# Transformer block with parallel latent and forgetting attention, gated and projected

A Trainium2 kernel in Tile, and a series of changes to it. Each change is traced through the code, then its result is given.

The first phase normalises the token tiles, transposes them on the tensor engine into the high and low halves `uTh` and `uTl`, and multiplies them by small weight columns `wsh` and `wsl` into the `psm` tiles. The attention phase then walks pairs of heads for both branches: float32r matmuls form scores, a running minimum and `AF.Exp` form the softmax, and DMA transposes place the probabilities for the value matmuls. The last phase gates both branches, merges them and applies the output projection and a post norm. Matmuls accumulate in single PSUM banks, the vector and scalar engines evacuate the results, and GpSimd takes some of the splits between SBUF tiles. Tensor-engine order is the code order under `manual_schedule`, instructions passed to `pin`, that is to `tc.keep_in_program_order`, keep code order, and everything else is ordered by tracked data dependencies, tile slots and `issue_after` edges.

## The inputs

The reference program's inputs, by name, type and shape:

~~~text
x: float32 [1, 512, 1024]
meta_tokens: float32 [16, 1024]
pre_norm_g: float32 [1, 1024]
w_in: float32 [1, 1024, 7600]
fox_forget_b: float32 [1, 16]
mla_q_norm_g: float32 [1, 256]
mla_kv_norm_g: float32 [1, 128]
w_uq: float32 [1, 256, 1536]
w_ukv: float32 [1, 128, 2048]
w_br_mla: float32 [1, 1024, 1024]
w_br_fox: float32 [1, 1024, 1024]
w_out: float32 [1, 1024, 1024]
post_norm_g: float32 [1, 1024]
~~~

## The kernel

This version passes the check below. Parts that the changes do not touch are left out, as marked.

~~~python
import math
from contextlib import ExitStack, nullcontext
import numpy as np
import concourse.bass as bass
import concourse.tile as tile
from concourse import mybir
from concourse.masks import make_identity
from concourse._compat import with_exitstack
F32 = mybir.dt.float32
F32R = mybir.dt.float32r
F16 = mybir.dt.float16
BF16 = mybir.dt.bfloat16
I32 = mybir.dt.int32
AF = mybir.ActivationFunctionType
ALU = mybir.AluOpType
AX = mybir.AxisListType
PSUM = bass.MemoryType.PSUM
DRAM = bass.MemoryType.DRAM
D = 1024
S = 512
META = 16
L = S + META
NH = 16
KD = D // 128
EPS = 1e-6
R_Q = 256
R_KV = 128
NOPE = 64
ROPE = 32
HD = 64
THETA = 10000.0
O_CQ, O_ZM, O_FQ, O_FK, O_FV, O_F, O_ZF, O_GA, O_GB = 0, 416, 1440, 2464, 3488, 4512, 4528, 5552, 6576
NSM = R_Q + R_KV + ROPE + NH
SC_MLA = 1.0 / math.sqrt(NOPE + ROPE)
SC_FOX = 1.0 / math.sqrt(HD)
NEG = -1.0e30
PSCALE = 512.0
GRP = ((0, 1, 2), (3,))
SF_STEP = 272
PN_STEP = 5
HALF = 272
ROW = 64
def f32(ap):
    return ap.bitcast(F32)
@with_exitstack
def block_kernel(ctx: ExitStack, tc: tile.TileContext, x, meta_tokens, pre_norm_g, w_in, fox_forget_b,
# ... lines 47 to 56 left out
    const = ctx.enter_context(tc.tile_pool(name="const", bufs=1))
    dram = ctx.enter_context(tc.tile_pool(name="dram", bufs=1, space=DRAM))
    ident = const.tile([128, 128], F32, tag="ident", name="ident")
    make_identity(nc, ident)
    eps_t = const.tile([128, 32], F32, tag="eps", name="eps_t")
    nc.gpsimd.memset(eps_t[:, 0:1], EPS)
    nc.gpsimd.memset(eps_t[:, 1:2], 4.0 * EPS)
    uT0 = [const.tile([128, KD, ROW + L - META], F32R, tag=n, name=n) for n in ("uTh", "uTl")]
    uTh, uTl = (t[:, :, ROW - META :] for t in uT0)
    padp = ctx.enter_context(tc.tile_pool(name="padp", bufs=1, side="right"))
    pad = padp.tile([128, 56], F32, tag="pad", name="pad")
    c_dram = dram.tile([2, NH, L], F32, tag="cdram", name="c_dram")
    qpe_dram = dram.tile([NH, 2, 2, 16, S], F32, tag="qpedram", name="qpe_dram")
    wp = ctx.enter_context(tc.tile_pool(name="wp", bufs=3))
    uid = [0]
    written, sums_out = [False], []
    behind, through, first_t, exps, halved, lowered = [], [], [], [], {}, {}
    def dma(out, src, start=None):
        with tc.issue_after(sums_out[1]) if written[0] and len(sums_out) == 2 else nullcontext():
            ins = (start or nc.sync.dma_start)(out=out, in_=src)
        if written[0]:
            tc.keep_in_program_order(ins)
        return ins.ins
    def mm(*a, **k):
        nc.tensor.matmul(*a, **k)
    def tps(*a):
        nc.tensor.transpose(*a)
    def split_lo(eng, lo, src, hi):
        return eng.tensor_tensor(out=lo, in0=src, in1=f32(hi), op=ALU.subtract)
    def wload(srcs):
        uid[0] += 1
        u = uid[0]
        raw = wp.tile([128, 1024], F32, tag="wraw", name=f"wraw{u}")
# ... lines 90 to 102 left out
    def wsplit(ld):
        u, raw, parts, n = ld
        wh, wl = (wp.tile([128, 1024], F32R, tag=t, name=f"{t}{u}") for t in ("wh", "wl"))
        with tc.issue_after(behind[0]) if behind else nullcontext():
            nc.scalar.copy(wh[:, :n], raw[:, :n])
        split_lo(low[0], wl[:, :n], raw[:, :n], wh[:, :n])
        return [(wh[:, o : o + w], wl[:, o : o + w]) for o, w in parts]
    def wunit(srcs):
        return wsplit(wload(srcs))
    def weights(srcs, wrap):
        st = {}
        def load():
            if "l" not in st:
                st["l"] = wload(srcs())
        def get():
            load()
            return wrap(wsplit(st["l"]))
        get.load = load
        return get
    def by_k(part, nk):
        h, l = (t.rearrange("p (k f) -> p k f", k=nk) for t in part)
        return (lambda k: h[:, k, :]), (lambda k: l[:, k, :])
    def passes(ps, wh, wl, ah, al, nk, sl):
        n = 0
        for k in range(nk):
            for w, a in ((wh, ah), (wh, al), (wl, ah)):
                mm(ps, w(k), a(k)[:, sl], start=(n == 0), stop=(n == 3 * nk - 1))
                n += 1
    thp = ctx.enter_context(tc.tile_pool(name="thp", bufs=5, side="right"))
    cctx = ExitStack()
    cqk = cctx.enter_context(tc.tile_pool(name="cqk", bufs=1))
    cTh = cqk.tile([128, 3, L], F32R, tag="cTh", name="cTh")
    cTl = cqk.tile([128, 3, L], F32R, tag="cTl", name="cTl")
    accp = ctx.enter_context(tc.tile_pool(name="accp", bufs=3, space=PSUM))
    def acc(name):
        return accp.tile([128, 512], F32, tag="acc", name=name)
    ths = {}
    def unit(name, getw, act, nk, sls, done):
        st = {}
        out = []
        def prep():
            if "w" not in st:
                st["w"] = getw()
            return True
        for i, sl in enumerate(sls):
            n = sl.stop - sl.start
            for k in range(nk):
                def fn(i=i, sl=sl, k=k, n=n):
                    if "b" not in st:
                        st["b"] = prep()
# ... lines 153 to 167 left out
    REAL = [slice(META, L)]
    ALLT = [slice(0, HALF), slice(HALF, L)]
    def u_act(k):
        return uTh[:, k, :], uTl[:, k, :]
    def cq_act(k):
        return cTh[:, k, :], cTl[:, k, :]
    def ckv_act(k):
        return cTh[:, 2, :], cTl[:, 2, :]
    def win_w(off, i):
        return weights(lambda: [win[:, :, off + 128 * i : off + 128 * i + 128]], lambda w: by_k(w[0], KD))
    def run(steps):
        for _, fn in steps:
            fn()
    fctx = ExitStack()
    hlp = fctx.enter_context(tc.tile_pool(name="hlp", bufs=2))
    fx = fctx.enter_context(tc.tile_pool(name="fx", bufs=1))
    CT = fx.tile([128, L], F32R, tag="CT", name="CT")
    ONE = fx.tile([128, 128], F32R, tag="ONE", name="ONE")
    KP = [fx.tile([128, L], F32R, tag=n, name=n) for n in ("KPH", "KPL")]
    nc.vector.memset(f32(CT), 0.0)
    nc.vector.memset(f32(ONE), 0.0)
    for h in range(2):
        nc.vector.memset(f32(ONE[64 * h : 64 * h + 2, :]), 1.0)
    nc.gpsimd.memset(f32(KP[1]), 0.0)
    hls = {}
    def hl_done(key, n, w):
        def done(i, ps):
            if i == 0:
                hls[key] = hlp.tile([128, 2, n], F32R, tag=f"hl{key[0]}", name="hl" + "".join(map(str, key)))
            hl = hls[key]
            o = w * i
            w_ = min(w, n - o)
            with tc.high_priority(offset=30):
                halved[key, i] = nc.scalar.copy(hl[:, 0, o : o + w_], ps).ins
                lowered[key, i] = split_lo(nc.vector, hl[:, 1, o : o + w_], ps, hl[:, 0, o : o + w_]).ins
        return done
    def q_fox(pr):
        return unit(f"fq{pr}", win_w(O_FQ, pr), u_act, KD, REAL, hl_done(("q", 1, pr), S, S))
    def k_fox(pr):
        halves = hl_done(("k", 1, pr), L, HALF)
        def done(i, ps):
            halves(i, ps)
            if pr and i:
                for h in range(2):
                    with tc.issue_after(first_t[0]) if pr == 1 else nullcontext():
                        dma(f32(CT[64 * h : 64 * h + 2, :]), c_dram[:, 2 * pr + h, :])
        return unit(f"fk{pr}", win_w(O_FK, pr), u_act, KD, ALLT, done)
    lctx = ExitStack()
    with ExitStack() as ph:
        pa = ph.enter_context(tc.tile_pool(name="pa", bufs=2))
        pa1 = ph.enter_context(tc.tile_pool(name="pa1", bufs=1))
        pal = lctx.enter_context(tc.tile_pool(name="pal", bufs=1, side="right"))
        ppt = ph.enter_context(tc.tile_pool(name="ppt", bufs=2, space=PSUM))
        pps = ph.enter_context(tc.tile_pool(name="pps", bufs=2, space=PSUM, side="right"))
        warm = pa1.tile([1, 16], F32, tag="warm", name="warm")
        nc.scalar.activation(warm[:, 0:1], eps_t[0:1, 0:1], AF.Sqrt)
        hts = {}
        halves = (slice(0, 512), slice(512, D))
        def load_h(t):
            pool, tag = (wp, "wraw") if t < 3 else (pa, "ht")
            hts[t] = pool.tile([128, D], F32, tag=tag, name=f"ht{t}")
            if t == 0:
                for sl in halves:
                    nc.sync.dma_start(hts[t][:, sl], x2[0:128, sl])
            elif t < 4:
                nc.sync.dma_start(hts[t], x2[128 * t : 128 * t + 128])
            else:
                nc.sync.dma_start(hts[t][0:META], meta_tokens)
        load_h(0)
        g8 = pa1.tile([KD, 128], F32, tag="g8", name="g8")
        nc.sync.dma_start(g8, pre_norm_g[0].rearrange("(k p) -> k p", p=128))
        gcol = pa1.tile([128, KD], F32, tag="gcol", name="gcol")
        load_h(1)
        wsh = pa1.tile([128, KD, NSM], F32R, tag="wsh", name="wsh")
        wsl = pa1.tile([128, KD, NSM], F32R, tag="wsl", name="wsl")
        wsr = []
        nsm0 = NSM - NH
        for c in range(4):
            r = pa.tile([128, 2, NSM], F32, tag="wsr", name=f"wsr{c}", bufs=4)
            nc.sync.dma_start(r[:, :, 0:nsm0], win[:, 2 * c : 2 * c + 2, 0:nsm0])
            nc.sync.dma_start(r[:, :, nsm0:], win[:, 2 * c : 2 * c + 2, O_F : O_F + NH])
            wsr.append(r)
        def small_hi(c, copy):
            return copy(wsh[:, 2 * c : 2 * c + 2, :], wsr[c])
        def small_lo(c, eng):
            cs = slice(2 * c, 2 * c + 2)
            return eng.tensor_tensor(out=wsl[:, cs, :], in0=wsr[c], in1=f32(wsh[:, cs, :]), op=ALU.subtract)
        for t in (2, 4, 3):
            load_h(t)
        gq = pa1.tile([128, R_Q + R_KV], F32, tag="gq", name="gq")
        nc.sync.dma_start(gq[:, 0:R_Q], mla_q_norm_g[0:1].broadcast_to([128, R_Q]))
        nc.sync.dma_start(gq[:, R_Q:], mla_kv_norm_g[0:1].broadcast_to([128, R_KV]))
        rt = pa1.tile([128, 5, 4, 16], F32, tag="rt", name="rt")
        nc.sync.dma_start(rt, rope_tok)
        fb = pa1.tile([NH, 1], F32, tag="fb", name="fb")
        nc.sync.dma_start(fb, fox_forget_b.rearrange("a h -> h a"))
        fa = pal.tile([NH, 3, L], F32, tag="fa", name="fa")
        nc.gpsimd.memset(fa[:, 2], 0.0)
        fT = pal.tile([NH, L], F32, tag="fT", name="fT")
        def rstd(dst, ss, n, epsc, rows, pin=lambda ins: ins):
            pin(nc.scalar.activation(dst, ss, AF.Sqrt, bias=eps_t[:rows, epsc : epsc + 1], scale=1.0 / n))
            pin(nc.vector.reciprocal(dst, dst))
        hns, sts, pts0, squared = {}, {}, {}, {}
        def squares(t, pin):
            rows = 128 if t < 4 else META
            ht = hts[t]
            hn = hns[t] = pa.tile([128, D], F32, tag="hn", name=f"hn{t}", bufs=3)
            st1 = sts[t] = pa.tile([128, 16], F32, tag="st1", name=f"st1_{t}")
            if t == 0:
                for i, sl in enumerate(halves):
                    pin(nc.scalar.activation(hn[:, sl], ht[:, sl], AF.Square, accum_out=st1[:, 2 + i : 3 + i]))
                pin(nc.vector.tensor_scalar(out=st1[:, 0:1], in0=st1[:, 2:3], scalar1=1.0 / D, scalar2=EPS, op0=ALU.mult,
                                            op1=ALU.add))
                pin(nc.scalar.activation(st1[:, 1:2], st1[:, 3:4], AF.Sqrt, bias=st1[:, 0:1], scale=1.0 / D))
                pin(nc.vector.reciprocal(st1[:, 1:2], st1[:, 1:2]))
            else:
                pin(nc.scalar.activation(hn[:rows], ht[:rows], AF.Square, accum_out=st1[:rows, 0:1]))
                rstd(st1[:rows, 1:2], st1[:rows, 0:1], D, 0, rows, pin)
        def scaled(t, pin):
            rows = 128 if t < 4 else META
            for sl in halves if t == 0 else [slice(0, D)]:
                pin(nc.vector.tensor_scalar(out=hns[t][:rows, sl], in0=hts[t][:rows, sl], scalar1=sts[t][:rows, 1:2],
                                            scalar2=None, op0=ALU.mult))
        def turn(t):
            rows = 128 if t < 4 else META
            for half in range(2):
                pt = acc(f"pt{t}_{half}").rearrange("p (a b) -> p a b", a=4) if t in (1, 4) else \
                    ppt.tile([128, 4, 128], F32, tag="pt", name=f"pt{t}_{half}")
                pts0[t, half] = pt
                for kk in range(4):
                    k = 4 * half + kk
                    tps(pt[:, kk, :rows], hns[t][:rows, 128 * k : 128 * k + 128], ident[:rows, :rows])
        def turned(t, lo, ks, pin):
            rows, d0 = (128, META + 128 * t) if t < 4 else (META, 0)
            for k in ks:
                src = pts0[t, k // 4][:, k % 4, :rows]
                hi, gk = uTh[:, k, d0 : d0 + rows], gcol[:, k : k + 1]
                if lo:
                    pin(nc.vector.scalar_tensor_tensor(out=uTl[:, k, d0 : d0 + rows], in0=src, scalar=gk, in1=f32(hi),
                                                       op0=ALU.mult, op1=ALU.subtract))
                else:
                    pin(nc.scalar.activation(hi, src, AF.Copy, scale=gk))
        def turned_all(t):
            rows, d0 = (128, META + 128 * t) if t < 4 else (META, 0)
            for half in range(2):
                um = pa.tile([128, 4, 16], F32, tag="um", name=f"um{t}_{half}")
                ks, ts = slice(4 * half, 4 * half + 4), slice(d0, d0 + rows)
                nc.vector.tensor_tensor(out=um, in0=pts0[t, half][:, :, :rows], op=ALU.mult,
                                        in1=gcol[:, ks].unsqueeze(2).broadcast_to([128, 4, rows]))
                nc.scalar.copy(uTh[:, ks, ts], um)
                split_lo(nc.vector, uTl[:, ks, ts], um, uTh[:, ks, ts])
        psms = {}
        def small(t, which, ks=range(KD)):
            d0, q0 = (META + 128 * t, 0) if t < 4 else (0, R_Q)
            if t not in psms:
                psms[t] = acc("psm4")[:, 0:NSM] if t == 4 else pps.tile([128, NSM], F32, tag="psm", name=f"psm{t}")
            ts = slice(d0, d0 + 128)
            for k in ks:
                for q, (u, w) in enumerate(((uTh, wsh), (uTl, wsh), (uTh, wsl))):
                    if q in which:
                        mm(psms[t][:, q0:], u[:, k, ts], w[:, k, q0:], start=(k == 0 and q == 0),
                           stop=(k == KD - 1 and q == 2))
        def back(t):
            rows, d0, q0 = (128, META + 128 * t, 0) if t < 4 else (META, 0, R_Q)
            psm = psms[t]
            sm = pa.tile([128, NSM], F32, tag="sm", name=f"sm{t}")
            st2 = pa.tile([128, 16], F32, tag="st2", name=f"st2_{t}")
# ... lines 335 to 339 left out
            tm = pa.tile([128, 2, 2, 16], F32, tag="tm", name=f"tm{t}")
            for i in range(2):
                for cs in range(2):
                    nc.vector.tensor_tensor(out=tm[:rows, i, cs], in0=psm[:rows, k0 + 16 * i : k0 + 16 * i + 16],
                                            in1=rt[:rows, t, 2 * i + cs], op=ALU.mult)
            nc.vector.tensor_tensor(out=sm[:rows, k0 : k0 + 32].rearrange("p (a b) -> p a b", a=2), in0=tm[:rows, 0],
                                    in1=tm[:rows, 1], op=ALU.add)
            rstd(st2[:rows, 2 + both[0][2] : 4], st2[:rows, both[0][2] : 2], 1, 0, rows)
            nc.scalar.copy(sm[:rows, k0 + 32 :], psm[:rows, k0 + 32 :])
            for a, b, i in both:
                nc.vector.scalar_tensor_tensor(out=sm[:rows, a:b], in0=psm[:rows, a:b], scalar=st2[:rows, 2 + i : 3 + i],
                                               in1=gq[:rows, a:b], op0=ALU.mult, op1=ALU.mult)
            return sm
        def latent(t, sm):
            rows, d0, q0 = (128, META + 128 * t, 0) if t < 4 else (META, 0, R_Q)
            k0 = R_Q + R_KV
            pc = pps.tile([128, 4, 128], F32, tag="pc", name=f"pc{t}", bufs=1)
            i0 = q0 // 128
            for i in range(i0, 3):
                tps(pc[:, i, :rows], sm[:rows, 128 * i : 128 * i + 128], ident[:rows, :rows])
            tps(pc[0 : ROPE + NH, 3, :rows], sm[:rows, k0:NSM], ident[:rows, :rows])
            ds = slice(d0, d0 + rows)
            with tc.high_priority(offset=60):
                nc.scalar.copy(cTh[:, i0:3, ds], pc[:, i0:3, :rows])
                nc.scalar.copy(KP[0][0:ROPE, ds], pc[0:ROPE, 3, :rows])
                nc.scalar.activation(fT[:, ds], pc[ROPE : ROPE + NH, 3, :rows], AF.Identity, bias=fb)
                split_lo(nc.vector, cTl[:, i0:3, ds], pc[:, i0:3, :rows], cTh[:, i0:3, ds])
                split_lo(nc.vector, KP[1][0:ROPE, ds], pc[0:ROPE, 3, :rows], KP[0][0:ROPE, ds])
        order = tc.manual_schedule(engines={mybir.EngineType.PE})
        ph.enter_context(order)
        pin = tc.keep_in_program_order
        free = lambda ins: ins
        spun = acc("spun")
        for _ in range(10):
            mm(spun, ONE, CT[:, 0:512], start=True, stop=True)
        gps = ppt.tile([128, 4, 128], F32, tag="pt", name="gps")
        tps(gps[:, 0, 0:KD], g8, ident[0:KD, 0:KD])
        squares(0, pin)
        scaled(0, pin)
        pin(nc.vector.tensor_copy(gcol, gps[:, 0, 0:KD]))
        turn(0)
        for _ in range(4):
            mm(spun, ONE, CT[:, 0:512], start=True, stop=True)
        squares(1, pin)
        scaled(1, pin)
        for c in range(3):
            pin(small_hi(c, nc.gpsimd.tensor_copy))
        turned(0, 0, range(KD), pin)
        small(0, (0,), range(2))
        turn(1)
        turned(0, 1, range(KD), pin)
        pin(small_lo(0, nc.gpsimd))
        turned(1, 0, range(KD), pin)
        turned(1, 1, range(KD), pin)
        pin(small_hi(3, nc.scalar.copy))
        small(0, (1,), range(2))
        small(0, (0, 1), range(2, 6))
        small(1, (0, 1), range(6))
        small(0, (0, 1), range(6, KD))
        small(1, (0, 1), range(6, KD))
        for c in (1, 2, 3):
            pin(small_lo(c, nc.vector))
        squares(2, pin)
        scaled(2, pin)
# ... lines 404 to 406 left out
        scaled(3, pin)
        small(0, (2,))
        sms = {0: back(0)}
        turn(2)
        turn(4)
        small(1, (2,))
        turned_all(4)
        turned(2, 0, range(KD), free)
        turned(2, 1, range(KD), free)
        sms[1] = back(1)
        three, first_half, second_half = (0, 1, 2), range(KD // 2), range(KD // 2, KD)
        small(4, three)
        sms[4] = back(4)
        latent(0, sms[0])
        turn(3)
        turned(3, 0, range(KD), free)
        turned(3, 1, range(KD), free)
        small(2, three, first_half)
        latent(1, sms[1])
        small(2, three, second_half)
# ... lines 427 to 444 left out
        ch = pal.tile([NH, 2, L], F32R, tag="ch", name="ch")
# ... lines 446 to 450 left out
        for i in range(2):
            for h in range(2):
                nc.sync.dma_start(f32(CT[64 * h + i : 64 * h + i + 1, :]), f32(ch[h : h + 1, i]))
        for i in range(2):
            sums_out.append(nc.sync.dma_start(c_dram[i], f32(ch[:, i])).ins)
    gctx = ctx.enter_context(ExitStack())
    PAIRED = [i + 4 * j for i in range(4) for j in range(2)]
    gates = [(i, 1) for i in range(KD)] + [(i, 0) for i in PAIRED]
    def gate_unit():
        i, br = gates.pop(0)
        def done(_, ps):
            ths[i, br] = thp.tile([128, S], F32, tag="th", name=f"th{i}{br}")
            nc.scalar.activation(ths[i, br], ps, AF.Tanh, scale=0.5)
        return unit(f"pg{i}{br}", win_w((O_GA, O_GB)[br], i), u_act, KD, REAL, done)
    with ExitStack() as att:
        att.enter_context(tc.manual_schedule(engines={mybir.EngineType.PE}))
        ac = att.enter_context(tc.tile_pool(name="ac", bufs=1))
        aw = att.enter_context(tc.tile_pool(name="aw", bufs=2))
        stp = att.enter_context(tc.tile_pool(name="stp", bufs=4, space=PSUM))
        ovp = att.enter_context(tc.tile_pool(name="ovp", bufs=1, space=PSUM))
        QP = ac.tile([128, S], F32R, tag="QP", name="QP")
        maskt = ac.tile([128, L + 16], BF16, tag="maskt", name="maskt")
        nc.gpsimd.memset(maskt, 0.0)
        nc.gpsimd.affine_select(out=maskt[:, 400:L], in_=maskt[:, 400:L], pattern=[[-1, 128]], base=0,
                                channel_multiplier=1, compare_op=ALU.is_ge, fill=NEG)
        pn = [ac.tile([128, 2, n, 128], F16, tag=f"pn{g}", name=f"pn{g}") for g, n in enumerate((17, 9))]
        pts = [ac.tile([128, 9, 512], F16, tag=f"pt{h}", name=f"pt{h}") for h in range(2)]
        vh = ac.tile([128, 9, 128], F16, tag="vh", name="vh")
        vps = [ac.tile([128, 9, 128], F16, tag=f"vp{s}", name=f"vp{s}") for s in range(2)]
        nc.gpsimd.memset(vh[:, 0], 0.0)
        for b in range(4):
            nc.gpsimd.memset(pn[b // 3][:, :, PN_STEP * b % 15, :], 0.0)
        gT = []
        wuqh = wuq.rearrange("p k (h e) -> p k h e", e=NOPE + ROPE)
        def load_qp(pr):
            dma(f32(QP), qpe_dram[2 * pr : 2 * pr + 2].rearrange("h i x f s -> (h i x f) s"))
        def q_mla(pr):
            ld = []
            def load():
                if not ld:
                    ld.append(wload([wuq[:, :, 192 * pr : 192 * pr + 192], wukv[:, 256 * pr : 256 * pr + 256]]))
            def get():
                load()
                u, raw, _, _ = ld[0]
                wh, wl = (wp.tile([128, 1024], F32R, tag=t, name=f"{t}{u}") for t in ("wh", "wl"))
                cuts = [(raw[:, 0:384].rearrange("p (b e) -> p b e", e=96)[:, :, 0:NOPE], lambda t: t[:, 0:256].rearrange("p (b e) -> p b e", e=NOPE)),
                        (raw[:, 384:640].rearrange("p (h a e) -> p a h e", h=2, a=2), lambda t: t[:, 256:512].rearrange("p (a h e) -> p a h e", a=2, h=2))]
                for src, to in cuts:
                    with tc.issue_after(behind[0]) if behind else nullcontext():
                        nc.scalar.copy(to(wh), src)
                for src, to in cuts:
                    split_lo(nc.gpsimd, to(wl), src, to(wh))
                w = mw[pr] = [(wh[:, o : o + 128], wl[:, o : o + 128]) for o in range(0, 512, 128)]
                return (lambda k: w[k][0]), (lambda k: w[k][1])
            get.load = load
            halves = hl_done(("q", 0, pr), S, S)
            def q_done(i, ps):
                halves(i, ps)
                if pr:
                    load_qp(pr)
            return unit(f"mq{pr}", get, cq_act, 2, REAL, q_done)
        def pe_unit(g):
            def room():
                if g == 0:
                    return [p.rearrange("p a b -> p (a b)")[:, 0 : 8 * S].bitcast(F32).rearrange("p (c s) -> p c s", c=4)
                            for p in pts]
                return gT[0][:, 4:8], gT[1][:, 4:8]
            def results(x):
                if g == 0:
                    return gT[x][:, 4:6]
                return room()[x][:, 2:4]
            if g == 0:
                nc.sync.dma_start(room()[0][:, 0:2], rope_pe)
            out = []
            w = {}
            def half(xi, ws=None):
                if ws:
                    w[0] = ws
                return (lambda k: w[0][2 * xi + k][0]), (lambda k: w[0][2 * xi + k][1])
            def srcs():
                if g:
                    tc.keep_in_program_order(nc.sync.dma_start(room()[0][:, 0:2], rope_pe))
                return [wuqh[:, k, 8 * g : 8 * g + 8, NOPE + 16 * x : NOPE + 16 * x + 16]
                        for x in range(2) for k in range(2)]
            for xi in range(2):
                get = (lambda: half(1)) if xi else weights(srcs, lambda ws: half(0, ws))
                def done(i, ps, xi=xi):
                    r0, tt = room()
                    for cs in range(2):
                        nc.vector.tensor_tensor(out=tt[:, 2 * xi + cs], in0=ps, in1=r0[:, cs], op=ALU.mult)
                out += unit(f"ppe{g}{xi}", get, cq_act, 2, REAL, done)
            def rest(x):
                tt, rr = room()[1], results(x)
                nc.gpsimd.tensor_tensor(out=tt[:, x], in0=tt[:, x], in1=tt[:, 3 - x], op=(ALU.subtract, ALU.add)[x])
                hi, lo = rr[:, 0], rr[:, 1]
                nc.gpsimd.tensor_copy(hi.bitcast(F32R), tt[:, x])
                split_lo(nc.gpsimd, lo.bitcast(F32R), tt[:, x], hi)
                if g:
                    store(x, 0, 8)
                else:
                    for h in range(2):
                        for i in range(2):
                            r = 64 * h + 32 * i + 16 * x
                            dma(f32(QP[r : r + 16]), rr[16 * h : 16 * h + 16, i])
            def store(x, a, b):
                for i in range(2):
                    dma(qpe_dram[8 * g + a : 8 * g + b, i, x], results(x)[16 * a : 16 * b, i])
            return out, rest, store
        mw = {}
        def k_mla(pr):
            return unit(f"mk{pr}", lambda: by_k(mw[pr][2], 1), ckv_act, 1, ALLT, hl_done(("k", 0, pr), L, HALF))
        vsc = {}
        def v_unit(br, pr):
# ... lines 564 to 569 left out
            def done(i, ps):
                if i == 0:
                    st["sc"] = aw.tile([128, 16], F32, tag="vsc", name=f"vsc{br}{pr}", bufs=4)
                    st["ps"] = ps
                sc = st["sc"]
                nc.vector.tensor_reduce(out=sc[:, i : i + 1], in_=ps, op=ALU.max, axis=AX.X, apply_absolute_value=True)
                if i == 0:
                    return
                nc.vector.tensor_scalar(out=sc[:, 2:3], in0=sc[:, 0:1], scalar1=sc[:, 1:2], scalar2=None, op0=ALU.max)
                nc.vector.tensor_single_scalar(out=sc[:, 2:3].bitcast(I32), in_=sc[:, 2:3].bitcast(I32),
                                               scalar=0x7F800000, op=ALU.bitwise_and)
                nc.vector.tensor_scalar(out=sc[:, 2:3], in0=sc[:, 2:3], scalar1=2.0 ** -100, scalar2=2.0 ** -14,
                                        op0=ALU.max, op1=ALU.mult)
                nc.vector.reciprocal(sc[:, 3:4], sc[:, 2:3])
                nc.gpsimd.tensor_scalar(out=sc[:, 4:5], in0=sc[:, 2:3], scalar1=0.5 / PSCALE, scalar2=None, op0=ALU.mult)
                lead = st["ps"][:, 0:META]
                nc.scalar.activation(vh[:, 0, 0:64].rearrange("p (r c) -> p r c", c=32)[:, :, 0:META],
                                     lead.unsqueeze(1).broadcast_to([128, 2, META]), AF.Copy, scale=sc[:, 3:4])
                parts = [(vh[:, 0, 64 : 64 + META], lead, vh[:, 0, 0:META])]
                for q, p in enumerate((st["ps"][:, META:], ps)):
                    p = p.rearrange("p (j c) -> p j c", c=128)
                    hi, lo = (vh[:, 4 * q + 1 : 4 * q + 5].rearrange("p (j l) c -> p j l c", l=2)[:, :, l] for l in range(2))
                    nc.scalar.activation(hi, p, AF.Copy, scale=sc[:, 3:4])
                    parts.append((lo, p, hi))
                for lo, p, hi in parts:
                    nc.vector.scalar_tensor_tensor(out=lo, in0=p, scalar=sc[:, 3:4], in1=hi, op0=ALU.mult, op1=ALU.subtract)
                vsc[br, pr] = sc[:, 4:5]
            def tr():
                dma(vps[br], vh.rearrange("p t c -> p (t c)"), nc.sync.dma_start_transpose)
            return unit(f"v{br}{pr}", get, act, nk, ALLT, done), [(0, tr)]
        sils = {}
        def z_unit(br, pr):
            def done(i, pz):
                sil = aw.tile([128, S], F32, tag="sil", name=f"sil{br}{pr}")
                with tc.high_priority(offset=60):
                    ins = nc.scalar.activation(sil, pz, AF.Tanh, scale=0.5)
                    nc.vector.scalar_tensor_tensor(out=sil, in0=sil, scalar=1.0, in1=pz, op0=ALU.add, op1=ALU.mult)
                if written[0] and not br:
                    behind.append(ins.ins)
                sils[br, pr] = sil
            return unit(f"z{br}{pr}", win_w((O_ZM, O_ZF)[br], pr), u_act, KD, REAL, done)
        def attention(br, pr):
# ... lines 612 to 614 left out
            def sets(h, b, c0, w):
                hs = slice(64 * h, 64 * h + 64)
                qs, ks = slice(128 * b, 128 * b + 128), slice(c0, c0 + w)
                out = [(q[hs, i, qs], k[hs, j, ks]) for i, j in ((0, 0), (1, 0), (0, 1))]
                if br:
                    return out + [(ONE[hs], CT[hs, ks])]
                return out + [(QP[hs, qs], KP[i][hs, ks]) for i in range(2)]
            sums, sfs = {}, {}
            exps[:] = [None, None]
            def sf_of(h, b):
                o, n = SF_STEP * (b % 3), 144 + 128 * b
                return sfs[b // 3][:, h, o : o + n]
            def scores(g):
                banks = (((0, 0, 144, 0), (1, 0, 272, 144)), ((2, 0, 400, 0),)) if g == 0 else \
                    (((3, 0, HALF, 0),), ((3, HALF, L - HALF, 0),))
                def fn():
                    if g == 0:
                        for t in ("nb", "su", "ri"):
                            sums[t] = aw.tile([128, 2, 4], F32, tag=t, name=f"{t}{nm_}")
                    sfs[g] = aw.tile([128, 2, (2 * SF_STEP + 400, L)[g]], F32, tag=f"sf{g}", name=f"sf{nm_}{g}", bufs=1)
                    for ib, parts in enumerate(banks):
                        ps = [stp.tile([128, 512], F32, tag="st", name=f"st{nm_}{g}{ib}{h}") for h in range(2)]
# ... lines 637 to 640 left out
                        for b, c0, w, o in parts:
                            m0 = 384 - 128 * b + c0
                            for h in range(2):
                                nb = sums["nb"][:, h, b : b + 1]
                                with tc.high_priority(offset=100):
                                    nc.vector.tensor_tensor_reduce(
                                        out=sf_of(h, b)[:, c0 : c0 + w], in0=ps[h][:, o : o + w],
                                        in1=maskt[:, m0 : m0 + w], scale=-scale, scalar=3.0e38 if c0 == 0 else nb,
                                        op0=ALU.add, op1=ALU.min, accum_out=nb)
                    with tc.high_priority(offset=60):
                        for b in GRP[g]:
                            for h in range(2):
                                sf = sf_of(h, b)
                                exps[g] = nc.scalar.activation(sf, sf, AF.Exp, bias=sums["nb"][:, h, b : b + 1],
                                                               scale=-1.0, accum_out=sums["su"][:, h, b : b + 1]).ins
                return fn
            def norm(g):
                def fn():
                    b0, nb_ = GRP[g][0], len(GRP[g])
                    su, ri = (sums[t][:, :, b0 : b0 + nb_] for t in ("su", "ri"))
                    nc.vector.tensor_scalar(out=su, in0=su, scalar1=1.0 / PSCALE, scalar2=None, op0=ALU.mult)
                    nc.vector.reciprocal(ri, su)
                    mt = aw.tile([128, 2, nb_, META], F32, tag=f"mt{g}", name=f"mt{nm_}{g}", bufs=1)
                    src = sfs[g][:, :, 0 : SF_STEP * nb_].rearrange("p h (b c) -> p h b c", b=nb_)[:, :, :, 0:META]
                    dst = pn[g][:, :, 0 : PN_STEP * nb_].rearrange("p h (b t) c -> p h b t c", b=nb_)[:, :, :, 0]
                    nc.gpsimd.tensor_tensor(out=mt, in0=src, in1=ri.unsqueeze(3).broadcast_to([128, 2, nb_, META]),
                                            op=ALU.mult)
                    hi, lo, hi2 = (dst[:, :, :, 32 * i : 32 * i + META] for i in range(3))
                    nc.gpsimd.tensor_copy(hi, mt)
                    nc.gpsimd.tensor_tensor(out=lo, in0=mt, in1=hi, op=ALU.subtract)
                    nc.gpsimd.tensor_copy(hi2, mt)
                    for b in GRP[g]:
                        for h in range(2):
                            sf = sf_of(h, b)[:, META:].rearrange("p (j c) -> p j c", c=128)
                            t0 = PN_STEP * (b % 3) + 1
                            hi, lo = (pn[g][:, h, t0 : t0 + 2 * b + 2].rearrange("p (j l) c -> p j l c", l=2)[:, :, i]
                                      for i in range(2))
                            rib = sums["ri"][:, h, b : b + 1]
                            nc.scalar.activation(hi, sf, AF.Copy, scale=rib)
                            nc.vector.scalar_tensor_tensor(out=lo, in0=sf, scalar=rib, in1=hi, op0=ALU.mult,
                                                           op1=ALU.subtract)
                    for b in GRP[g]:
                        for h in range(2):
                            t0 = PN_STEP * (b % 3)
                            through[:] = [dma(pts[h][:, 0 : 2 * b + 3, 128 * b : 128 * b + 128],
                                              pn[g][:, h, t0 : t0 + 2 * b + 3].rearrange("p t c -> p (t c)"),
                                              nc.sync.dma_start_transpose)]
                return fn
            def values():
                po = ovp.tile([128, 512], F32, tag="ov", name=f"ov{nm_}")
                ph = [po[64 * h : 64 * h + 64] for h in range(2)]
                for h in range(2):
                    mm(ph[h], vps[br][0:80, 0, 64 * h : 64 * h + 64], pts[h][0:80, 0], start=True, stop=False)
                for j in range(4):
                    for i, (v, p) in enumerate(((0, 0), (0, 1), (1, 0))):
                        for h in range(2):
                            mm(ph[h][:, 128 * j :], vps[br][:, 1 + 2 * j + v, 64 * h : 64 * h + 64], pts[h][:, 1 + 2 * j + p, 128 * j :], start=False,
                               stop=(j == 3 and i == 2))
                nc.vector.scalar_tensor_tensor(out=gT[br][:, pr, :], in0=po, scalar=vsc[br, pr], in1=sils[br, pr],
                                               op0=ALU.mult, op1=ALU.mult)
            return scores(0), scores(1), norm(0), norm(1), values
        def in_order():
            written[0] = True
        stages = [(br, pr) for pr in range(NH // 2) for br in (1, 0)]
        vts = {}
        def feed(br, pr):
            q = (q_mla, q_fox)[br](pr)
            k = (k_mla, k_fox)[br](pr)
            v, vts[br, pr] = v_unit(br, pr)
            return q, k, v
        def ahead(steps):
            fns = [fn for _, fn in steps if hasattr(fn, "load")]
            for n, fn in enumerate(fns):
                fn.nxt = [f.load for f in fns[n + 1 : n + 4]]
# ... lines 715 to 741 left out
        for r in (64, 32, 96):
            nc.sync.dma_start(f32(KP[0][r : r + ROPE]), f32(KP[0][0:ROPE]))
        nc.sync.dma_start(f32(KP[1][64 : 64 + ROPE]), f32(KP[1][0:ROPE]))
        lctx.close()
        gpool = gctx.enter_context(tc.tile_pool(name="gpool", bufs=1, side="right"))
        gT += [gpool.tile([128, KD, S], F32, tag=n, name=n) for n in ("gT0", "gT1")]
# ... lines 748 to 752 left out
        for si, (br, pr) in enumerate(stages):
# ... lines 754 to 760 left out
            if si == 0:
                run(fill[3:5])
                run(vts[1, 0] + pe_rest)
                n0()
                low[0] = nc.vector
                for ahead_ in [fn.prep for _, fn in fill[5:] if hasattr(fn, "prep")][:2]:
                    ahead_()
                low[0] = nc.gpsimd
                n1()
                first_t.extend(through)
                run(fill[5:])
            else:
# ... lines 773 to 805 left out
    with ExitStack() as mg:
        mg.enter_context(tc.manual_schedule(engines={mybir.EngineType.PE}))
        m1 = mg.enter_context(tc.tile_pool(name="m1", bufs=1, side="right"))
        mgg = ExitStack()
        m2 = mgg.enter_context(tc.tile_pool(name="m2", bufs=1))
        HK = KD // 2
        gh, gl = (m2.tile([128, KD, S], F32R, tag=n, name=n) for n in ("gh", "gl"))
        tb = [m1.tile([128, HK, 512], F32, tag=f"tb{n}", name=f"tb{n}") for n in range(4)]
        a1 = [m1.tile([128, HK, 256], F32R, tag=n, name=n) for n in ("a1h", "a1l")]
        a2 = [m1.tile([128, HK, S], F32R, tag=n, name=n) for n in ("a2h", "a2l")]
# ... lines 816 to 818 left out
        def halved_g(br):
            for k in range(KD):
                nc.scalar.copy(gh[:, k], gT[br][:, k])
                split_lo(nc.vector, gl[:, k], gT[br][:, k], gh[:, k])
        def py(i, br):
            def get():
                return by_k(wunit([wbr[br][:, :, 128 * i : 128 * i + 128]])[0], KD)
            def done(_, ps):
                nc.vector.scalar_tensor_tensor(out=gT[br][:, i], in0=ths[i, br], scalar=1.0, in1=ps, op0=ALU.add, op1=ALU.mult)
# ... lines 828 to 834 left out
        def tsum(n, half):
            ks = slice(2 * half, 2 * half + 2)
            t11, t12, t22, t21 = (t[:, ks] for t in tb)
            out, a, b = ((t11, t12, t11), (t12, t22, t12), (t22, t22, t11), (t21, t21, t22))[n]
            nc.vector.tensor_tensor(out=out, in0=a, in1=b, op=ALU.subtract)
# ... lines 840 to 875 left out
        o1 = mg.enter_context(tc.tile_pool(name="o1", bufs=1))
        op5 = mg.enter_context(tc.tile_pool(name="op5", bufs=5, space=PSUM))
        yo, xr = (o1.tile([128, 4, D], F32, tag=n, name=n) for n in ("yo", "xr"))
        gp = o1.tile([128, D], F32, tag="gp", name="gp")
        ss = pad[:, 16:32].rearrange("p (t n) -> p t n", t=4)
        jk = op5.tile([128, 512], F32, tag="po", name="jk")
# ... lines 882 to 885 left out
        def plain(kb, n, c):
            k0 = HK * kb + 2 * c
            return by_k(wunit([wout[:, k0 : k0 + 2, 512 * n : 512 * n + 512]])[0], 2)
        def summed(n, c):
            uid[0] += 1
            raw = tb[n][:, 2 * c : 2 * c + 2].rearrange("p k f -> p (k f)")
            return by_k(wsplit((uid[0], raw, [(0, 1024)], 1024))[0], 2)
        def block(ps, a, t0, w, c, r, first, last, cs=slice(0, 512)):
            q = 0
            for kk in range(2):
                k = 2 * c + kk
                ts = slice(t0 + 128 * r, t0 + 128 * r + 128)
                for x, b in ((a[0], w[0]), (a[1], w[0]), (a[0], w[1])):
                    mm(ps[r][:, cs], x[:, k, ts], b(kk)[:, cs], start=(first and c == 0 and q == 0), stop=(last and c == 1 and q == 5),
                       skip_group_check=True)
                    q += 1
        def product(ps, a, t0, getw, first, last):
            for c in range(2):
                w = getw(c)
                for r in range(2):
                    block(ps, a, t0, w, c, r, first, last)
        def squares_of(src, t, n, w=512):
            nc.scalar.activation(jk[:, :w], src, AF.Square, accum_out=ss[:, t, n : n + 1])
        def first_sum(t, n):
            nc.vector.tensor_scalar(out=ss[:, t, 2:3], in0=ss[:, t, n : n + 1], scalar1=1.0 / D, scalar2=4.0 * EPS,
                                    op0=ALU.mult, op1=ALU.add)
        def scaled_g(t, sl, src=None):
            nc.vector.tensor_tensor(out=yo[:, t, sl], in0=yo[:, t, sl] if src is None else src, in1=gp[:, sl], op=ALU.mult)
        def finish_t(t, n, order):
            nc.scalar.activation(ss[:, t, 3:4], ss[:, t, n : n + 1], AF.Sqrt, bias=ss[:, t, 2:3], scale=1.0 / D)
            nc.vector.reciprocal(ss[:, t, 3:4], ss[:, t, 3:4])
            for sl_ in order:
                nc.vector.scalar_tensor_tensor(out=yo[:, t, sl_], in0=yo[:, t, sl_], scalar=ss[:, t, 3:4],
                                               in1=xr[:, t, sl_], op0=ALU.mult, op1=ALU.add)
                nc.sync.dma_start(out2[128 * t : 128 * t + 128, sl_], yo[:, t, sl_])
        X, Z = ([op5.tile([128, 512], F32, tag="po", name=f"{n}{r}") for r in range(2)] for n in "xz")
        Y = [acc(f"y{r}") for r in range(2)]
# ... lines 923 to 965 left out
_INS = ['x', 'meta_tokens', 'pre_norm_g', 'w_in', 'fox_forget_b', 'mla_q_norm_g', 'mla_kv_norm_g', 'w_uq', 'w_ukv',
        'w_br_mla', 'w_br_fox', 'w_out', 'post_norm_g']
_OUTS = [((1, S, D), 'float32')]
def _rope_tables():
# ... lines 970 to 978 left out
    pe = np.stack([np.tile(cos[META:].T, (8, 1)), np.tile(sin[META:].T, (8, 1))], axis=1)
    return {'rope_tok': tok, 'rope_pe': np.ascontiguousarray(pe)}
def kernel(**inputs):
# ... lines 982 to 988 left out
    for name in _INS + ['rope_tok', 'rope_pe']:
        a = np.ascontiguousarray(inputs[name] if name in inputs else tables[name])
        arrays[f"in_{name}_dram"] = a
        args.append(nc.dram_tensor(f"in_{name}_dram", a.shape, _mybir.dt.from_np(a.dtype), kind="ExternalInput").ap())
    for i, (shape, dtype) in enumerate(_OUTS):
        dt = _mybir.dt.from_np(np.dtype(dtype))
        args.append(nc.dram_tensor(f"out_{i}_dram", shape, dt, kind="ExternalOutput").ap())
# ... lines 996 to 1000 left out
~~~

## The check

Each version is built for the chip and then run in the instruction-level simulator with its race detector on. The run must end, and the outputs must be finite and agree with the reference within bounds. A version can fail by a data race (a PSUM bank conflict among them), a semaphore race, a deadlock, NaN or inf, wrong values, a read of memory that it has not written, or a refusal by the build. The simulator fills memory that was never written with NaN and refuses most reads of bytes that still belong to an earlier tile. Tile gives a tile its slot at its first write; tiles of one tag take their slots in the order in which the code first writes them, while other ready work may be reordered; a deadlock over slots is found when the kernel is built.

## Change 1, to the kernel above

~~~diff
--- before.py
+++ after.py
@@ -188,7 +188,6 @@
     nc.vector.memset(f32(ONE), 0.0)
     for h in range(2):
         nc.vector.memset(f32(ONE[64 * h : 64 * h + 2, :]), 1.0)
-    nc.gpsimd.memset(f32(KP[1]), 0.0)
     hls = {}
     def hl_done(key, n, w):
         def done(i, ps):
@@ -220,20 +219,24 @@
         ppt = ph.enter_context(tc.tile_pool(name="ppt", bufs=2, space=PSUM))
         pps = ph.enter_context(tc.tile_pool(name="pps", bufs=2, space=PSUM, side="right"))
         warm = pa1.tile([1, 16], F32, tag="warm", name="warm")
-        nc.scalar.activation(warm[:, 0:1], eps_t[0:1, 0:1], AF.Sqrt)
+        pin = tc.keep_in_program_order
         hts = {}
         halves = (slice(0, 512), slice(512, D))
         def load_h(t):
             pool, tag = (wp, "wraw") if t < 3 else (pa, "ht")
             hts[t] = pool.tile([128, D], F32, tag=tag, name=f"ht{t}")
             if t == 0:
-                for sl in halves:
-                    nc.sync.dma_start(hts[t][:, sl], x2[0:128, sl])
+                nc.sync.dma_start(hts[t][:, halves[0]], x2[0:128, halves[0]])
+                pin(nc.scalar.dma_start(hts[t][:, halves[1]], x2[0:128, halves[1]]))
             elif t < 4:
                 nc.sync.dma_start(hts[t], x2[128 * t : 128 * t + 128])
             else:
                 nc.sync.dma_start(hts[t][0:META], meta_tokens)
         load_h(0)
+        pin(nc.scalar.activation(warm[:, 0:1], eps_t[0:1, 0:1], AF.Sqrt))
+        wf = pa1.tile([128, KD, NH], F32, tag="wf", name="wf")
+        nc.gpsimd.dma_start(wf, win[:, :, O_F : O_F + NH])
+        nc.gpsimd.memset(f32(KP[1]), 0.0)
         g8 = pa1.tile([KD, 128], F32, tag="g8", name="g8")
         nc.sync.dma_start(g8, pre_norm_g[0].rearrange("(k p) -> k p", p=128))
         gcol = pa1.tile([128, KD], F32, tag="gcol", name="gcol")
@@ -274,8 +277,9 @@
             hn = hns[t] = pa.tile([128, D], F32, tag="hn", name=f"hn{t}", bufs=3)
             st1 = sts[t] = pa.tile([128, 16], F32, tag="st1", name=f"st1_{t}")
             if t == 0:
-                for i, sl in enumerate(halves):
-                    pin(nc.scalar.activation(hn[:, sl], ht[:, sl], AF.Square, accum_out=st1[:, 2 + i : 3 + i]))
+                pin(nc.scalar.activation(hn[:, halves[0]], ht[:, halves[0]], AF.Square, accum_out=st1[:, 2:3]))
+                pin(nc.vector.tensor_tensor_reduce(out=hn[:, halves[1]], in0=ht[:, halves[1]], in1=ht[:, halves[1]], scale=1.0,
+                                                   scalar=0.0, op0=ALU.mult, op1=ALU.add, accum_out=st1[:, 3:4]))
                 pin(nc.vector.tensor_scalar(out=st1[:, 0:1], in0=st1[:, 2:3], scalar1=1.0 / D, scalar2=EPS, op0=ALU.mult,
                                             op1=ALU.add))
                 pin(nc.scalar.activation(st1[:, 1:2], st1[:, 3:4], AF.Sqrt, bias=st1[:, 0:1], scale=1.0 / D))
@@ -367,10 +371,9 @@
                 split_lo(nc.vector, KP[1][0:ROPE, ds], pc[0:ROPE, 3, :rows], KP[0][0:ROPE, ds])
         order = tc.manual_schedule(engines={mybir.EngineType.PE})
         ph.enter_context(order)
-        pin = tc.keep_in_program_order
         free = lambda ins: ins
         spun = acc("spun")
-        for _ in range(10):
+        for _ in range(8):
             mm(spun, ONE, CT[:, 0:512], start=True, stop=True)
         gps = ppt.tile([128, 4, 128], F32, tag="pt", name="gps")
         tps(gps[:, 0, 0:KD], g8, ident[0:KD, 0:KD])
@@ -382,22 +385,20 @@
             mm(spun, ONE, CT[:, 0:512], start=True, stop=True)
         squares(1, pin)
         scaled(1, pin)
-        for c in range(3):
+        pin(nc.gpsimd.tensor_copy(wsh[:, :, nsm0:], wf))
+        for c in range(4):
             pin(small_hi(c, nc.gpsimd.tensor_copy))
+        turn(1)
         turned(0, 0, range(KD), pin)
-        small(0, (0,), range(2))
-        turn(1)
         turned(0, 1, range(KD), pin)
-        pin(small_lo(0, nc.gpsimd))
+        pin(nc.gpsimd.tensor_tensor(out=wsl[:, :, nsm0:], in0=wf, in1=f32(wsh[:, :, nsm0:]), op=ALU.subtract))
+        for c in (0, 1):
+            pin(small_lo(c, nc.gpsimd))
         turned(1, 0, range(KD), pin)
         turned(1, 1, range(KD), pin)
-        pin(small_hi(3, nc.scalar.copy))
-        small(0, (1,), range(2))
-        small(0, (0, 1), range(2, 6))
-        small(1, (0, 1), range(6))
-        small(0, (0, 1), range(6, KD))
-        small(1, (0, 1), range(6, KD))
-        for c in (1, 2, 3):
+        small(0, (0, 1))
+        small(1, (0, 1))
+        for c in (2, 3):
             pin(small_lo(c, nc.vector))
         squares(2, pin)
         scaled(2, pin)
@@ -762,10 +763,8 @@
                 run(fill[3:5])
                 run(vts[1, 0] + pe_rest)
                 n0()
-                low[0] = nc.vector
                 for ahead_ in [fn.prep for _, fn in fill[5:] if hasattr(fn, "prep")][:2]:
                     ahead_()
-                low[0] = nc.gpsimd
                 n1()
                 first_t.extend(through)
                 run(fill[5:])
~~~

The change loads the forget columns separately into `wf`, sends half of `ht0` through the scalar queue, squares that half on the vector engine, reorders `turn(1)` and `small`, and leaves `low[0]` alone around `prep`. Two things are to be checked: whether `wsh` and `wsl` hold right forget columns when both `wf` and `wsr` write them, and whether `turn(1)` can get its `acc` slots before `turned(0)`.

`wf` is loaded from `win[:, :, O_F : O_F + NH]`, and `wsr[c][:, :, nsm0:]` from the same 16 columns of rows 2c and 2c + 1. The copy of `wf` into `wsh[:, :, nsm0:]` comes first, and the four `small_hi` copies then write equal values over it. `wsl[:, :, nsm0:]` receives `wf` minus those `wsh` columns, and each `small_lo` writes the same difference again. All `wsh` writes stand above `small(0, (0, 1))`, and all `wsl` writes stand above `small(0, (2,))`. The tracked write and read edges keep that order, so the forget columns are right.

`accp` has `bufs=3`. `spun` holds one slot, and `turn(1)` first writes `pt1_0` and `pt1_1`, which take the other two with no release needed. Its input `hns[1]` comes from `scaled(1, pin)` above it. `turned(0)` reads `pt0_0` and `pt0_1`, which live in `ppt`, so neither call waits on the other. In `psm0`, only k 0 with q 0 has `start` true, and that matmul is issued once.

Verdict: it passes the check.

Result: the version passed the check.

## Change 2, on top of change 1

~~~diff
--- before.py
+++ after.py
@@ -246,15 +246,14 @@
         wsr = []
         nsm0 = NSM - NH
         for c in range(4):
-            r = pa.tile([128, 2, NSM], F32, tag="wsr", name=f"wsr{c}", bufs=4)
-            nc.sync.dma_start(r[:, :, 0:nsm0], win[:, 2 * c : 2 * c + 2, 0:nsm0])
-            nc.sync.dma_start(r[:, :, nsm0:], win[:, 2 * c : 2 * c + 2, O_F : O_F + NH])
+            r = pa.tile([128, 2, nsm0], F32, tag="wsr", name=f"wsr{c}", bufs=4)
+            nc.sync.dma_start(r, win[:, 2 * c : 2 * c + 2, 0:nsm0])
             wsr.append(r)
         def small_hi(c, copy):
-            return copy(wsh[:, 2 * c : 2 * c + 2, :], wsr[c])
+            return copy(wsh[:, 2 * c : 2 * c + 2, 0:nsm0], wsr[c])
         def small_lo(c, eng):
             cs = slice(2 * c, 2 * c + 2)
-            return eng.tensor_tensor(out=wsl[:, cs, :], in0=wsr[c], in1=f32(wsh[:, cs, :]), op=ALU.subtract)
+            return eng.tensor_tensor(out=wsl[:, cs, 0:nsm0], in0=wsr[c], in1=f32(wsh[:, cs, 0:nsm0]), op=ALU.subtract)
         for t in (2, 4, 3):
             load_h(t)
         gq = pa1.tile([128, R_Q + R_KV], F32, tag="gq", name="gq")
@@ -371,9 +370,10 @@
                 split_lo(nc.vector, KP[1][0:ROPE, ds], pc[0:ROPE, 3, :rows], KP[0][0:ROPE, ds])
         order = tc.manual_schedule(engines={mybir.EngineType.PE})
         ph.enter_context(order)
+        pin = tc.keep_in_program_order
         free = lambda ins: ins
         spun = acc("spun")
-        for _ in range(8):
+        for _ in range(10):
             mm(spun, ONE, CT[:, 0:512], start=True, stop=True)
         gps = ppt.tile([128, 4, 128], F32, tag="pt", name="gps")
         tps(gps[:, 0, 0:KD], g8, ident[0:KD, 0:KD])
@@ -381,22 +381,23 @@
         scaled(0, pin)
         pin(nc.vector.tensor_copy(gcol, gps[:, 0, 0:KD]))
         turn(0)
-        for _ in range(4):
+        for _ in range(3):
             mm(spun, ONE, CT[:, 0:512], start=True, stop=True)
         squares(1, pin)
         scaled(1, pin)
         pin(nc.gpsimd.tensor_copy(wsh[:, :, nsm0:], wf))
         for c in range(4):
             pin(small_hi(c, nc.gpsimd.tensor_copy))
-        turn(1)
         turned(0, 0, range(KD), pin)
         turned(0, 1, range(KD), pin)
+        small(0, (0, 1), range(2))
+        turn(1)
         pin(nc.gpsimd.tensor_tensor(out=wsl[:, :, nsm0:], in0=wf, in1=f32(wsh[:, :, nsm0:]), op=ALU.subtract))
         for c in (0, 1):
             pin(small_lo(c, nc.gpsimd))
         turned(1, 0, range(KD), pin)
         turned(1, 1, range(KD), pin)
-        small(0, (0, 1))
+        small(0, (0, 1), range(2, KD))
         small(1, (0, 1))
         for c in (2, 3):
             pin(small_lo(c, nc.vector))
~~~

The change drops the forget columns from `wsr`, narrows `small_hi` and `small_lo` to `nsm0` columns, moves the first two k steps of `small(0, (0, 1))` before `turn(1)`, and alters the `spun` counts. Two things are to be checked: whether `wf` fills every forget column of `wsh` and `wsl` before `small` reads it, and whether the split `psm0` accumulation starts once and covers each k once.

`nsm0` is 432 - 16 = 416. The copy `pin(nc.gpsimd.tensor_copy(wsh[:, :, nsm0:], wf))` fills columns 416 to 431 for all eight k, and the four `small_hi` copies fill columns 0 to 415, two k each. All five stand above `small(0, (0, 1), range(2))`, which reads `wsh` and not `wsl`. The GpSimd subtract and four `small_lo` calls fill `wsl` in the same two column ranges above its first reader, `small(0, (2,))`. Tracked read-after-write edges hold each reader back.

The `psm0` group has 4 matmuls from `range(2)`, 12 from `range(2, KD)` and 8 from q 2, which is 8 k times 3. `start` is true only at k 0, q 0, and `stop` only at k 7, q 2. Between the parts, `turn(1)` writes `accp` tiles and `small(1, (0, 1))` writes `psm1`. The pools take 3 + 2 + 2 + 1 = 8 banks, one per tile, and the PSUM page of the Trainium skill confines clearing of `has_written` to the bank written. The partial sums therefore survive.

Verdict: it passes the check.

Result: the version passed the check.

## Change 3, to the kernel above

~~~diff
--- before.py
+++ after.py
@@ -473,13 +473,14 @@
         nc.gpsimd.memset(maskt, 0.0)
         nc.gpsimd.affine_select(out=maskt[:, 400:L], in_=maskt[:, 400:L], pattern=[[-1, 128]], base=0,
                                 channel_multiplier=1, compare_op=ALU.is_ge, fill=NEG)
-        pn = [ac.tile([128, 2, n, 128], F16, tag=f"pn{g}", name=f"pn{g}") for g, n in enumerate((17, 9))]
-        pts = [ac.tile([128, 9, 512], F16, tag=f"pt{h}", name=f"pt{h}") for h in range(2)]
+        pn = [ac.tile([128, n, 2, 128], F16, tag=f"pn{g}", name=f"pn{g}") for g, n in enumerate((17, 9))]
+        ptt = ac.tile([128, 18, 512], F16, tag="pt", name="pt")
+        pts = [ptt.rearrange("p (t h) c -> p h t c", h=2)[:, h] for h in range(2)]
         vh = ac.tile([128, 9, 128], F16, tag="vh", name="vh")
         vps = [ac.tile([128, 9, 128], F16, tag=f"vp{s}", name=f"vp{s}") for s in range(2)]
         nc.gpsimd.memset(vh[:, 0], 0.0)
         for b in range(4):
-            nc.gpsimd.memset(pn[b // 3][:, :, PN_STEP * b % 15, :], 0.0)
+            nc.gpsimd.memset(pn[b // 3][:, PN_STEP * b % 15], 0.0)
         gT = []
         wuqh = wuq.rearrange("p k (h e) -> p k h e", e=NOPE + ROPE)
         def load_qp(pr):
@@ -512,8 +513,8 @@
         def pe_unit(g):
             def room():
                 if g == 0:
-                    return [p.rearrange("p a b -> p (a b)")[:, 0 : 8 * S].bitcast(F32).rearrange("p (c s) -> p c s", c=4)
-                            for p in pts]
+                    return [ptt[:, 8 * n : 8 * n + 8].rearrange("p a b -> p (a b)").bitcast(F32).rearrange("p (c s) -> p c s", c=4)
+                            for n in range(2)]
                 return gT[0][:, 4:8], gT[1][:, 4:8]
             def results(x):
                 if g == 0:
@@ -662,7 +663,7 @@
                     nc.vector.reciprocal(ri, su)
                     mt = aw.tile([128, 2, nb_, META], F32, tag=f"mt{g}", name=f"mt{nm_}{g}", bufs=1)
                     src = sfs[g][:, :, 0 : SF_STEP * nb_].rearrange("p h (b c) -> p h b c", b=nb_)[:, :, :, 0:META]
-                    dst = pn[g][:, :, 0 : PN_STEP * nb_].rearrange("p h (b t) c -> p h b t c", b=nb_)[:, :, :, 0]
+                    dst = pn[g][:, 0 : PN_STEP * nb_].rearrange("p (b t) h c -> p h b t c", b=nb_)[:, :, :, 0]
                     nc.gpsimd.tensor_tensor(out=mt, in0=src, in1=ri.unsqueeze(3).broadcast_to([128, 2, nb_, META]),
                                             op=ALU.mult)
                     hi, lo, hi2 = (dst[:, :, :, 32 * i : 32 * i + META] for i in range(3))
@@ -673,18 +674,17 @@
                         for h in range(2):
                             sf = sf_of(h, b)[:, META:].rearrange("p (j c) -> p j c", c=128)
                             t0 = PN_STEP * (b % 3) + 1
-                            hi, lo = (pn[g][:, h, t0 : t0 + 2 * b + 2].rearrange("p (j l) c -> p j l c", l=2)[:, :, i]
+                            hi, lo = (pn[g][:, t0 : t0 + 2 * b + 2, h].rearrange("p (j l) c -> p j l c", l=2)[:, :, i]
                                       for i in range(2))
                             rib = sums["ri"][:, h, b : b + 1]
                             nc.scalar.activation(hi, sf, AF.Copy, scale=rib)
                             nc.vector.scalar_tensor_tensor(out=lo, in0=sf, scalar=rib, in1=hi, op0=ALU.mult,
                                                            op1=ALU.subtract)
                     for b in GRP[g]:
-                        for h in range(2):
-                            t0 = PN_STEP * (b % 3)
-                            through[:] = [dma(pts[h][:, 0 : 2 * b + 3, 128 * b : 128 * b + 128],
-                                              pn[g][:, h, t0 : t0 + 2 * b + 3].rearrange("p t c -> p (t c)"),
-                                              nc.sync.dma_start_transpose)]
+                        t0, n = PN_STEP * (b % 3), 2 * b + 3
+                        through[:] = [dma(ptt[:, 0 : 2 * n, 128 * b : 128 * b + 128],
+                                          pn[g][:, t0 : t0 + n].rearrange("p t h c -> p (t h c)"),
+                                          nc.sync.dma_start_transpose)]
                 return fn
             def values():
                 po = ovp.tile([128, 512], F32, tag="ov", name=f"ov{nm_}")
~~~

The change interleaves the two heads in `pn` and in one tile `ptt`, so that one DMA transpose per block moves both heads. Two things are to be checked: whether every `pts[h]` view read in `values` names the block the merged transpose wrote for that head, and whether the scratch that `room` takes from `ptt` is finished with before the transposes overwrite it.

The source `pn[g][:, t0 : t0 + n].rearrange("p t h c -> p (t h c)")` puts tile t of head h at 128-column chunk 2t + h. The transpose writes that chunk to row 2t + h of `ptt`, and `pts[h]` is the `"p (t h) c -> p h t c"` view, whose row t is that same row. With n = 2b + 3, block 3 fills rows 0 to 17 of 18. `values` reads `pts[h]` row 1 + 2j + p from column 128j on, so its highest row, 2j + 2, lies within 2b + 2 for every block b >= j. Each row read was written for its own head.

`room` for g 0 takes rows 0 to 7 and 8 to 15 of `ptt`; 8 x 512 F16 elements give the 4 x 512 F32 elements it views. The first transposes into `ptt` come from `n0()`, printed after `run(vts[1, 0] + pe_rest)`. `rest` combines the products in place in `tt`, which is still in `ptt`, and its high and low results go to `gT`. Both uses now name one tile, so the tracked write-after-read edges hold each transpose until the readers above it of the scratch bytes that it overwrites have finished.

Verdict: it passes the check.

Result: the version passed the check.

## Change 4, on top of change 2

~~~diff
--- before.py
+++ after.py
@@ -370,10 +370,9 @@
                 split_lo(nc.vector, KP[1][0:ROPE, ds], pc[0:ROPE, 3, :rows], KP[0][0:ROPE, ds])
         order = tc.manual_schedule(engines={mybir.EngineType.PE})
         ph.enter_context(order)
-        pin = tc.keep_in_program_order
         free = lambda ins: ins
         spun = acc("spun")
-        for _ in range(10):
+        for _ in range(8):
             mm(spun, ONE, CT[:, 0:512], start=True, stop=True)
         gps = ppt.tile([128, 4, 128], F32, tag="pt", name="gps")
         tps(gps[:, 0, 0:KD], g8, ident[0:KD, 0:KD])
@@ -383,15 +382,15 @@
         turn(0)
         for _ in range(3):
             mm(spun, ONE, CT[:, 0:512], start=True, stop=True)
+        small(0, (0, 1), range(2))
         squares(1, pin)
         scaled(1, pin)
         pin(nc.gpsimd.tensor_copy(wsh[:, :, nsm0:], wf))
         for c in range(4):
             pin(small_hi(c, nc.gpsimd.tensor_copy))
+        turn(1)
         turned(0, 0, range(KD), pin)
         turned(0, 1, range(KD), pin)
-        small(0, (0, 1), range(2))
-        turn(1)
         pin(nc.gpsimd.tensor_tensor(out=wsl[:, :, nsm0:], in0=wf, in1=f32(wsh[:, :, nsm0:]), op=ALU.subtract))
         for c in (0, 1):
             pin(small_lo(c, nc.gpsimd))
~~~

The change moves the first two k steps of `small(0, (0, 1))` ahead of `squares(1)`, moves `turn(1)` ahead of `turned(0)`, and issues eight opening `spun` matmuls. Two things are to be checked: whether `turn(1)` has free `acc` slots at its new place, and whether `uTh`, `uTl` and `wsh` have been written for k 0 and 1 before the moved `small` reads them.

`accp` has three slots. `spun` holds one, and `pt1_0` and `pt1_1` take the other two; `hns[1]` is written by `scaled(1, pin)` above `turn(1)`. That place holds.

The moved `small(0, (0, 1), range(2))` issues `mm(psms[t][:, q0:], u[:, k, ts], w[:, k, q0:]` with t = 0, so it reads columns 16 to 143 of `uTh` at k 0 and 1. Those columns are written by `turned(0, 0, range(KD), pin)`, which now stands below it. With the read first in the code, the recorded edge makes the write wait for the read, and nothing makes the matmul wait for the write. The tensor engine keeps code order, so after `turn(0)` and three `spun` matmuls it reads `uTh` columns that hold nothing.

`wsh` is a second fault, since the `wf` copy and `small_hi` also stand below. `uTh` is met first because it is the stationary operand, which the TensorE page of the Trainium skill says is loaded before the moving operand streams.

Verdict: it reads memory that it has not written, or goes out of bounds.

Result: the version read memory that it had not written, or went out of bounds.

~~~text
RuntimeError: Attempt to read data for sbuf tensor uTh_68 (id: 8) accessed memory that's uninitialized
~~~

## Change 5, on top of change 2

~~~diff
--- before.py
+++ after.py
@@ -276,9 +276,8 @@
             hn = hns[t] = pa.tile([128, D], F32, tag="hn", name=f"hn{t}", bufs=3)
             st1 = sts[t] = pa.tile([128, 16], F32, tag="st1", name=f"st1_{t}")
             if t == 0:
-                pin(nc.scalar.activation(hn[:, halves[0]], ht[:, halves[0]], AF.Square, accum_out=st1[:, 2:3]))
-                pin(nc.vector.tensor_tensor_reduce(out=hn[:, halves[1]], in0=ht[:, halves[1]], in1=ht[:, halves[1]], scale=1.0,
-                                                   scalar=0.0, op0=ALU.mult, op1=ALU.add, accum_out=st1[:, 3:4]))
+                for i, sl in enumerate(halves):
+                    pin(nc.scalar.activation(hn[:, sl], ht[:, sl], AF.Square, accum_out=st1[:, 2 + i : 3 + i]))
                 pin(nc.vector.tensor_scalar(out=st1[:, 0:1], in0=st1[:, 2:3], scalar1=1.0 / D, scalar2=EPS, op0=ALU.mult,
                                             op1=ALU.add))
                 pin(nc.scalar.activation(st1[:, 1:2], st1[:, 3:4], AF.Sqrt, bias=st1[:, 0:1], scale=1.0 / D))
@@ -370,10 +369,9 @@
                 split_lo(nc.vector, KP[1][0:ROPE, ds], pc[0:ROPE, 3, :rows], KP[0][0:ROPE, ds])
         order = tc.manual_schedule(engines={mybir.EngineType.PE})
         ph.enter_context(order)
-        pin = tc.keep_in_program_order
         free = lambda ins: ins
         spun = acc("spun")
-        for _ in range(10):
+        for _ in range(8):
             mm(spun, ONE, CT[:, 0:512], start=True, stop=True)
         gps = ppt.tile([128, 4, 128], F32, tag="pt", name="gps")
         tps(gps[:, 0, 0:KD], g8, ident[0:KD, 0:KD])
~~~

The change squares both halves of `ht0` on the scalar engine again, drops the second assignment of `pin`, and issues eight opening `spun` matmuls. Two things are to be checked: whether columns 2 and 3 of `st1` each receive their half's sum before the pinned `tensor_scalar` and `Sqrt` read them, and whether every use of `pin` still finds the earlier definition.

The loop over `halves` issues two pinned `AF.Square` activations. At i = 0 the sum goes to `st1[:, 2:3]`, and at i = 1 to `st1[:, 3:4]`. The vector `tensor_scalar` below reads column 2 and writes column 0, and the scalar `Sqrt` reads column 3 with column 0 as its bias. Each pair is a tracked write and read, so the reader waits for the writer's completion, also where both run on the scalar engine. Column 1 becomes the square root of both sums over D plus EPS, then its reciprocal. The squares write disjoint halves of `hn`, which `scaled(0, pin)` overwrites afterwards.

`pin = tc.keep_in_program_order` is still assigned right after the `warm` tile, above `load_h` and its first call. The dropped line assigned the same method in the same function, so `load_h(0)`, `squares(0, pin)` and every later use find that one definition. The eight `spun` matmuls each have `start=True, stop=True` in `spun`'s own bank, and no accumulation crosses from one to the next.

Verdict: it passes the check.

Result: the version passed the check.

## Change 6, on top of change 2

~~~diff
--- before.py
+++ after.py
@@ -226,8 +226,8 @@
             pool, tag = (wp, "wraw") if t < 3 else (pa, "ht")
             hts[t] = pool.tile([128, D], F32, tag=tag, name=f"ht{t}")
             if t == 0:
-                nc.sync.dma_start(hts[t][:, halves[0]], x2[0:128, halves[0]])
-                pin(nc.scalar.dma_start(hts[t][:, halves[1]], x2[0:128, halves[1]]))
+                for sl in halves:
+                    nc.sync.dma_start(hts[t][:, sl], x2[0:128, sl])
             elif t < 4:
                 nc.sync.dma_start(hts[t], x2[128 * t : 128 * t + 128])
             else:
@@ -370,10 +370,9 @@
                 split_lo(nc.vector, KP[1][0:ROPE, ds], pc[0:ROPE, 3, :rows], KP[0][0:ROPE, ds])
         order = tc.manual_schedule(engines={mybir.EngineType.PE})
         ph.enter_context(order)
-        pin = tc.keep_in_program_order
         free = lambda ins: ins
         spun = acc("spun")
-        for _ in range(10):
+        for _ in range(8):
             mm(spun, ONE, CT[:, 0:512], start=True, stop=True)
         gps = ppt.tile([128, 4, 128], F32, tag="pt", name="gps")
         tps(gps[:, 0, 0:KD], g8, ident[0:KD, 0:KD])
@@ -381,23 +380,22 @@
         scaled(0, pin)
         pin(nc.vector.tensor_copy(gcol, gps[:, 0, 0:KD]))
         turn(0)
-        for _ in range(3):
+        for _ in range(4):
             mm(spun, ONE, CT[:, 0:512], start=True, stop=True)
         squares(1, pin)
         scaled(1, pin)
         pin(nc.gpsimd.tensor_copy(wsh[:, :, nsm0:], wf))
         for c in range(4):
             pin(small_hi(c, nc.gpsimd.tensor_copy))
+        turn(1)
         turned(0, 0, range(KD), pin)
         turned(0, 1, range(KD), pin)
-        small(0, (0, 1), range(2))
-        turn(1)
         pin(nc.gpsimd.tensor_tensor(out=wsl[:, :, nsm0:], in0=wf, in1=f32(wsh[:, :, nsm0:]), op=ALU.subtract))
         for c in (0, 1):
             pin(small_lo(c, nc.gpsimd))
         turned(1, 0, range(KD), pin)
         turned(1, 1, range(KD), pin)
-        small(0, (0, 1), range(2, KD))
+        small(0, (0, 1))
         small(1, (0, 1))
         for c in (2, 3):
             pin(small_lo(c, nc.vector))
~~~

The change loads both halves of `ht0` from the sync queue, moves `turn(1)` before `turned(0)`, joins `small(0, (0, 1))` into one call, and alters the `spun` counts. Two things are to be checked: whether `turn(1)` can take its `acc` slots without waiting on later PE work, and whether both halves of `hts[0]` have landed before the scalar and vector squares read them.

`turn(1)` writes `pt1_0` and `pt1_1` through `acc`, whose pool has `bufs=3`. The only earlier `acc` tile is `spun`, so 1 + 2 = 3 slots are enough and no release is awaited. The transposes read `hns[1]`, written by `scaled(1, pin)` above them. The next `acc` tiles belong to `turn(4)`, below both `turned(1)` calls that read `pt1_0` and `pt1_1`. `turn(1)` therefore waits on no later tensor-engine work.

The loop in `load_h` issues one `nc.sync.dma_start` for columns 0 to 511 and one for 512 to 1023 of `hts[0]`. The scalar `AF.Square` reads the first range and the vector `tensor_tensor_reduce` the second. Each has a tracked edge from the DMA that writes its range, and that edge waits for completion, so issue order on the queue carries no weight.

The joined `small(0, (0, 1))` runs k 0 to 7 once, below both `turned(0)` calls. Its single `start` falls at k 0, q 0, and the earlier `range(2)` call is removed.

Verdict: it passes the check.

Result: the version passed the check.
